# A change to a kernel

A Trainium2 kernel in Tile for eight cores. Each change is traced through the code before it is run; then its result is given, and at the end why.

## The inputs

From the reference program:

~~~python
D_MODEL = 1024
BATCH = 1
SEQ = 1024
DEPTH = 1
DEC_BATCH = 1
DEC_SEQ = 2048
PAST_LEN = 128
FOURIER_GROUPS = 4
FOURIER_GROUP_DIM = 128
FOURIER_WIDTH = FOURIER_GROUPS * FOURIER_GROUP_DIM
N_HEADS = 8
N_KV_HEADS = 2
HEAD_DIM = 64
ATTN_WIDTH = N_HEADS * HEAD_DIM
KV_WIDTH = N_KV_HEADS * HEAD_DIM
WINDOW = 128
BLOCK = 128
N_BUCKETS = 32
MAX_DISTANCE = 128
MIX_WIDTH = FOURIER_WIDTH + ATTN_WIDTH
IN_WIDTH = FOURIER_WIDTH + ATTN_WIDTH + 2 * KV_WIDTH
N_EXPERTS = 16
CAPACITY_FACTOR = 2
D_EXPERT = 1024
EPS = 1e-6
kernel_name = "hybrid_fnet_swa_ec_encoder"
_drawn_inputs = setup_float32
def setup_float32(seed: int = 0) -> dict:
    key = jax.random.key(0)
    ks = jax.random.split(key, 16)
    f32 = jnp.float32
    nrm = lambda k, shape, scale: jax.random.normal(k, shape, f32) * scale
    return {
        "x_prompt": nrm(ks[0], (BATCH, SEQ, D_MODEL), 1.0),
        "x_sample": nrm(ks[1], (DEC_BATCH, DEC_SEQ, D_MODEL), 1.0),
        "w_in": nrm(ks[2], (DEPTH, D_MODEL, IN_WIDTH), D_MODEL ** -0.5),
        "w_fourier": nrm(ks[3], (DEPTH, FOURIER_GROUPS, FOURIER_GROUP_DIM, FOURIER_GROUP_DIM), FOURIER_GROUP_DIM ** -0.5),
        "attn_sink": nrm(ks[4], (DEPTH, N_HEADS), 0.5),
        "rel_bias": nrm(ks[5], (N_BUCKETS, N_HEADS), 0.1),
        "w_out": nrm(ks[6], (DEPTH, MIX_WIDTH, D_MODEL), MIX_WIDTH ** -0.5),
        "norm_mix": 1.0 + nrm(ks[7], (DEPTH, D_MODEL), 0.02),
        "norm_ffn": 1.0 + nrm(ks[8], (DEPTH, D_MODEL), 0.02),
        "w_router": nrm(ks[9], (DEPTH, D_MODEL, N_EXPERTS), D_MODEL ** -0.5),
        "w_gate": nrm(ks[10], (DEPTH, N_EXPERTS, D_MODEL, D_EXPERT), D_MODEL ** -0.5),
        "w_up": nrm(ks[11], (DEPTH, N_EXPERTS, D_MODEL, D_EXPERT), D_MODEL ** -0.5),
        "w_down": nrm(ks[12], (DEPTH, N_EXPERTS, D_EXPERT, D_MODEL), D_EXPERT ** -0.5),
        "norm_final": 1.0 + nrm(ks[13], (D_MODEL,), 0.02),
    }
def setup_float32(seed=0):
    import zlib
    import numpy as np
    out = dict(_drawn_inputs(seed))
    spreads = {}
    factors = {'attn_sink': 8.0,
     'rel_bias': 5.646,
     'norm_mix': 4.055,
     'norm_ffn': 3.86,
     'norm_final': 2.745}
    for name, (base, spread) in spreads.items():
        noise = np.random.default_rng([zlib.crc32(name.encode()), seed]).standard_normal(out[name].shape)
        drawn = base * np.exp(spread * noise) if base else spread * noise
        out[name] = __import__('jax').numpy.asarray(drawn.astype(out[name].dtype))
    for name, factor in factors.items():
        out[name] = (out[name] * factor).astype(out[name].dtype)
    return out
def setup_inputs():
    return {k: jnp.asarray(v).astype(jnp.bfloat16) for k, v in setup_float32(0).items()}
~~~

## The kernel

This version passes the check below. Parts that the changes do not touch are left out, as marked.

~~~python
import ml_dtypes
import numpy as np
import concourse.bass as bass
import concourse.libnrt as libnrt
from concourse import mybir
from concourse.libnrt import PhysicalAddress
from concourse.kernels.custom_comms.operand import get_peer_info
BF = mybir.dt.bfloat16
F16 = mybir.dt.float16
F32 = mybir.dt.float32
U32 = mybir.dt.uint32
AF = mybir.ActivationFunctionType
ALU = mybir.AluOpType
AX = mybir.AxisListType
EPS = 1e-6
NEG = -1e30
GROUPS = [list(range(8))]
KM = 15
NIT = 6
SLO = -127.0
SHI = 1.0
def input_shard_spec():
    e = (None, ("core_a", "core_b", "hbm"), None, None)
    return {"w_gate": e, "w_up": e, "w_down": e}
def t5_bucket(rel):
    ret = np.where(rel > 0, 16, 0)
    n = np.abs(rel)
    large = 8 + (np.log(np.maximum(n, 1).astype(np.float32) / np.float32(8)) / np.float32(np.log(16.0)) * np.float32(8)).astype(np.int32)
    large = np.minimum(large, 15)
    return ret + np.where(n < 8, n, large)
def make_consts():
# ... lines 32 to 49 left out
    same = (q[:, None] == q[None, :]) / np.sqrt(8)
# ... lines 51 to 55 left out
    same = (q8[:, None] == q8[None, :]) / 4.0
# ... lines 57 to 60 left out
    oh = np.zeros((33, 512), np.float32)
    oh[t5_bucket(rel), np.arange(512)] = 1
# ... lines 63 to 69 left out
    c["iota"] = np.tile(np.arange(256), (128, 1)).astype(np.float16)
# ... lines 71 to 93 left out
def kernel(tc, ins, outs):
    nc = tc.nc
    C = make_consts()
    K = {n: nc.inline_tensor(a, name="cst_" + n) for n, a in C.items()}
    pid = nc.partition_id()
    xp, xs = ins["x_prompt"][0], ins["x_sample"][0]
    Hd = [nc.dram_tensor("h_p", [1024, 1024], F16), nc.dram_tensor("h_s", [2048, 1024], F16)]
    Pd = [[nc.dram_tensor("p_p", [1024, 1024], BF)],
          [nc.dram_tensor("p_s0", [2048, 512], BF), nc.dram_tensor("p_s1", [2048, 512], BF)]]
    bd = nc.dram_tensor("bias_d", [8, 512], BF)
# ... lines 104 to 108 left out
    wg0 = ctx.enter_context(tc.sbuf_pool(name="wg0", bufs=1))
    psp = ctx.enter_context(tc.psum_pool(name="ps", bufs=8))
    def ps(shape, dt=F32):
        return psp.tile(shape, dt, tag="bank", name="bank")
    alt = [0]
    def evac(out, in_, eng=None):
        alt[0] += 1
        e = eng or ("v" if alt[0] % 2 else "s")
        if e == "v":
            return nc.vector.tensor_copy(out, in_)
        return nc.scalar.copy(out, in_)
    pacm = tc.sbuf_pool(name="ph1", bufs=1)
    pa = pacm.__enter__()
    def cload(pool, name, shape, dt, src=None, eng=None):
        t = pool.tile(shape, dt, name="c_" + name)
        (eng or nc.sync).dma_start(out=t[:], in_=K[name][:, :] if src is None else src)
        return t
    XC1 = pa.tile([128, 8, 512], BF, name="XCs")
    XS1 = pa.tile([128, 8, 256], BF, name="XSs")
    for _ in range(2):
        pa.tile([128, 8, 384], BF, name="SQ0", tag="SQ", bufs=2)
    for _ in range(2):
        pa.tile([128, 2, 4, 128], F16, name="UV0", tag="UV", bufs=2)
    TW = pa.tile([128, 3, 3, 128], F16, name="TW")
    CW = pa.tile([128, 4, 256], F16, name="CW")
    XS = [pa.tile([128, 8, 128], BF, name="XSp"), XS1]
    ZF = {1: pa.tile([128, 4, 256], F16, name="zfT1"), 0: pa.tile([128, 4, 128], F16, name="zfT0")}
    RBC = {"s1": pa.tile([128, 256], F32, name="rbs1"), "c1": pa.tile([128, 512], F32, name="rbc1"), "s0": pa.tile([128, 128], F32, name="rbs0")}
    Z = pa.tile([128, 512], BF, name="Z")
    WF = pa.tile([128, 4, 128], BF, name="WF")
    XC = [pa.tile([128, 8, 384], BF, name="XCp"), XC1]
    WI = pa.tile([128, 8, 1280], BF, name="WI")
    RBC["c0"] = pa.tile([128, 384], F32, name="rbc0")
    WG = WI[:].bitcast(F16)
    wi = ins["w_in"][0].rearrange("(k p) n -> p k n", p=128)
    def tload(dst, src):
        nc.sync.dma_start_transpose(out=dst, in_=src)
# ... lines 146 to 150 left out
    RB = pa.tile([33, 8], BF, name="RB")
# ... lines 152 to 154 left out
    gm = pa.tile([128, 8], BF, name="gm")
# ... lines 156 to 164 left out
    sink = cp.tile([128, 8], BF, name="sink")
# ... lines 166 to 170 left out
    WO = pb.tile([128, 8, 1024], BF, name="WO", tag="big")
    nc.sync.dma_start(out=WO[:], in_=ins["w_out"][0].rearrange("(k p) n -> p k n", p=128))
    XR = cp.tile([128, 3, 1024], BF, name="XR")
# ... lines 174 to 176 left out
    GF = cp.tile([128, 1024], BF, name="GF")
    nc.sync.dma_start(out=GF[:], in_=ins["norm_ffn"][:, :].to_broadcast([128, 1024]))
    WR = cp.tile([128, 8, 16], BF, name="WR")
# ... lines 180 to 182 left out
    iota = cload(cp, "iota", [128, 256], F16, eng=nc.sync)
    val = cload(cp, "val", [128, 2 * 24 * 4], F16, eng=nc.sync)
    scan = cload(cp, "scan", [128, 96], F32, eng=nc.sync)
    GL = cp.tile([128, 1024], BF, name="GL")
    nc.sync.dma_start(out=GL[:], in_=ins["norm_final"][:].unsqueeze(0).to_broadcast([128, 1024]))
    W = {}
    chain = []
    def bulk(out, in_):
        i = nc.sync.dma_start(out=out, in_=in_)
        if len(chain) >= 2:
            tc.add_manual_dep(i.ins, chain[-2].ins.name, mybir.DependencyInfo(mybir.DependencyClass.Sync, mybir.DependencyReason.DATA), reason="bulk loads in pairs")
        chain.append(i)
    def wload(pool, n, e):
        t = pool.tile([128, 8, 1024], BF, name=f"{n}{e}")
        src = ins["w_" + n][0, e].rearrange("(k p) n -> p k n", p=128)
        for c in range(0, 8, 2):
            bulk(t[:, c:c + 2, :], src[:, c:c + 2, :])
        W[n, e] = t
# ... lines 201 to 205 left out
    epst = cp.tile([128, 1], F32, name="epst")
    nc.vector.memset(epst[:], EPS)
    mhalf = cp.tile([128, 1], F32, name="mhalf")
    nc.vector.memset(mhalf[:], -0.5)
    onesb = pa.tile([128, 128], BF, name="onesb")
    nc.vector.memset(onesb[:], 1.0 / 1024)
    gmf = pa.tile([128, 8], F32, name="gmf")
    nc.vector.tensor_copy(gmf[:], gm[:])
    sinkf = cp.tile([128, 8], F32, name="sinkf")
# ... lines 215 to 217 left out
    bsb = pa.tile([8, 512], BF, name="bsb")
    nc.vector.tensor_copy(bsb[:], pt[:])
    nc.gpsimd.dma_start(out=bd[:, :], in_=bsb[:])
    B1 = pb.tile([128, 8, 384], BF, name="B1", tag="b1")
    src = bd[:, :]
    BQ = pa.tile([128, 8, 384], BF, name="BQ", tag="SQ", bufs=2)
    nc.gpsimd.dma_start(out=BQ[:], in_=bass.AP(tensor=src.tensor, offset=src.offset, ap=[[1, 128], [512, 8], [1, 384]]))
    RTC = {}
    def stats(nm, X, n, tok):
        pt = ps([128, n])
        nt = n // 128
        if tok:
            pt2 = ps([128, 2 * nt])
        for kh in range(2):
            SQ = pa.tile([128, 4, n], BF, name="SQ" + nm, tag="SQ", bufs=2)
            nc.vector.tensor_tensor(SQ[:, 0:2], X[:, 4 * kh:4 * kh + 2], X[:, 4 * kh:4 * kh + 2], ALU.mult)
            nc.scalar.activation(SQ[:, 2:4], X[:, 4 * kh + 2:4 * kh + 4], AF.Square)
            for k in range(4):
                nc.tensor.matmul(pt[:], lhsT=onesb[:], rhs=SQ[:, k, :], start=kh == 0 and k == 0, stop=kh == 1 and k == 3)
            if tok:
                for t in range(nt):
                    for k in range(4):
                        nc.tensor.matmul(pt2[:, kh * nt + t:kh * nt + t + 1], lhsT=SQ[:, k, t * 128:(t + 1) * 128], rhs=onesb[:, 0:1], start=k == 0, stop=k == 3)
        r = RBC[nm]
        nc.scalar.activation(r[:], pt[:], AF.Ln, bias=epst[:])
        nc.scalar.activation(r[:], r[:], AF.Exp, scale=-0.5)
        if tok:
            r = pa.tile([128, nt], F32, name="rt" + nm)
            nc.vector.tensor_copy(r[:], pt2[:, 0:nt])
            nc.vector.tensor_tensor(r[:], r[:], pt2[:, nt:2 * nt], ALU.add)
            nc.scalar.activation(r[:], r[:], AF.Ln, bias=epst[:])
            nc.scalar.activation(r[:], r[:], AF.Exp, scale=-0.5)
            RTC[nm] = r
    stats("s1", XS[1], 256, False)
    stats("c1", XC[1], 512, True)
    for k in range(8):
        if k % 4 == 3:
            nc.gpsimd.tensor_scalar(WG[:, k, :], WI[:, k, :], gmf[:, k:k + 1], 1.0, ALU.mult, ALU.mult)
        else:
            nc.vector.tensor_scalar(WG[:, k, :], WI[:, k, :], gmf[:, k:k + 1], None, ALU.mult)
    for s in range(2):
        pt = ps([128, 512])
# ... lines 260 to 265 left out
    Y = pb.tile([128, 3, 2, 512], F16, name="Y", tag="yy")
    def fourier(seq):
        n = 128 * (1 + seq)
        zfT = ZF[seq]
        for m in range(4):
            pt = ps([128, n])
            for k in range(8):
                nc.tensor.matmul(pt[:], lhsT=WG[:, k, m * 128:(m + 1) * 128], rhs=XS[seq][:, k, :], start=k == 0, stop=k == 7)
            nc.vector.tensor_tensor(zfT[:, m, :], pt[:], RBC[f"s{seq}"][:], ALU.mult)
        for t in range(seq, 1 + 2 * seq):
            l = t - seq
            UV = pa.tile([128, 2, 4, 128], F16, name="UV", tag="UV", bufs=2)
            for gh in range(2):
                pt = ps([128, 2, 2, 128])
                for g2 in range(2):
                    g = gh * 2 + g2
                    nc.tensor.matmul(pt[:, g2].rearrange("p a b -> p (a b)"), lhsT=zfT[:, g, l * 128:(l + 1) * 128], rhs=CW[:, g, :], start=True, stop=True)
                evac(UV[:, :, gh * 2:gh * 2 + 2, :], pt[:].rearrange("p g v d -> p v g d"))
            u = UV[:, 0].rearrange("p g d -> p (g d)")
            v = UV[:, 1].rearrange("p g d -> p (g d)")
            pr = ps([128, 512])
            nc.tensor.matmul(pr[:], lhsT=TW[:, t, 0], rhs=u, start=True, stop=False)
            nc.tensor.matmul(pr[:], lhsT=TW[:, t, 2], rhs=v, start=False, stop=True)
            pi = ps([128, 512])
            nc.tensor.matmul(pi[:], lhsT=TW[:, t, 0], rhs=v, start=True, stop=False)
            nc.tensor.matmul(pi[:], lhsT=TW[:, t, 1], rhs=u, start=False, stop=True)
            evac(Y[:, t, 0, :], pr[:])
            evac(Y[:, t, 1, :], pi[:])
    qT, kT, V = {}, {}, {}
    def qkv(seq):
        nq, nk = (128, 384) if seq == 0 else (256, 512)
        X, rb, rt = XC[seq], RBC[f"c{seq}"], RTC[f"c{seq}"]
        if seq == 0:
            QK = pb.tile([128, 1664], F16, name="QK", tag="g4", bufs=4)
            qT[0] = QK[:, 0:512].rearrange("p (m n) -> p m n", m=4)
            KV = QK[:, 512:1664].rearrange("p (m n) -> p m n", m=3)
        else:
            qT[seq] = pb.tile([128, 4, nq], F16, name=f"qT{seq}", tag="g4", bufs=4)
            KV = pb.tile([128, 3, nk], F16, name=f"KV{seq}", tag="g4", bufs=4)
        kT[seq] = (KV[:, 0, :], KV[:, 2, :])
        V[seq] = KV[:, 1, :].rearrange("p (t d) -> p t d", d=128)
        pt = ps([128, nk])
        for k in range(8):
            nc.tensor.matmul(pt[:], lhsT=WG[:, k, 1024:1152], rhs=X[:, k, :], start=k == 0, stop=k == 7)
        nc.vector.tensor_tensor(kT[seq][0], pt[:], rb[:], ALU.mult)
        nc.scalar.copy(KV[0:64, 2, :], KV[64:128, 0, :])
        nc.scalar.copy(KV[64:128, 2, :], KV[0:64, 0, :])
        yield
        for m in range(4):
            pt = ps([128, nq])
            for k in range(8):
                nc.tensor.matmul(pt[:], lhsT=WG[:, k, 512 + m * 128:640 + m * 128], rhs=X[:, k, 128:128 + nq], start=k == 0, stop=k == 7)
            nc.vector.scalar_tensor_tensor(qT[seq][:, m, :], pt[:], 0.125, rb[:, 128:128 + nq], ALU.mult, ALU.mult)
            yield
        for t in range(nk // 128):
            pt = ps([128, 128])
            for k in range(8):
                nc.tensor.matmul(pt[:], lhsT=X[:, k, t * 128:(t + 1) * 128], rhs=WG[:, k, 1152:1280], start=k == 0, stop=k == 7)
            nc.scalar.activation(V[seq][:, t, :], pt[:], AF.Copy, scale=rt[:, t:t + 1])
            yield
    A = [pb.tile([128, 1, 8, 64], F16, name="Ap"), pb.tile([128, 2, 8, 64], F16, name="As")]
    def attend(seq):
        heads = [(b, h) for b in range(1 + seq) for h in range(8)]
        st = {}
        blk = {}
        def score(i):
            b, h = heads[i]
            if h == 0:
                nm = cp.tile([128, 8], F32, name="nm", tag="nm", bufs=2)
                den = cp.tile([128, 8], F32, name="den", tag="den", bufs=2)
                blk[b] = (nm, den)
            nm, den = blk[b]
            m, par, s = h // 2, h % 2, h // 4
            rows = slice(64 * par, 64 * par + 64)
            ed = {(0, 0): [(0, 0), (1, 256)], (1, 0): [(2, 0)], (1, 1): [(3, 256)]}[seq, b]
            sp = ps([128, 384])
            nc.tensor.matmul(sp[:], lhsT=qT[seq][rows, m, b * 128:(b + 1) * 128], rhs=kT[seq][s ^ par][rows, b * 128:b * 128 + 384], start=True, stop=False)
            for j, (v, c) in enumerate(ed):
                nc.tensor.matmul(sp[:, c:c + 128], lhsT=ident[:], rhs=edge[:, v, :], start=False, stop=j == len(ed) - 1)
            tt = pb.tile([128, 384], F32, name="tt", tag="tt", bufs=3)
            nc.vector.tensor_tensor_reduce(tt[:], sp[:], B1[:, h, :], -1.0, sinkf[:, h:h + 1], ALU.add, ALU.min, accum_out=nm[:, h:h + 1])
            P = pb.tile([128, 384], F16, name="P", tag="P", bufs=4)
            nc.scalar.activation(P[:], tt[:], AF.Exp, bias=nm[:, h:h + 1], scale=-1.0, accum_out=den[:, h:h + 1])
            st[i] = P
        def trans(i):
            P = st.pop(i)
            tp = ps([128, 3, 128], F16)
            for j in range(3):
                nc.tensor.transpose(tp[:, j, :], P[:, j * 128:(j + 1) * 128], ident[:])
            PT = pb.tile([128, 3, 128], F16, name="PT", tag="PT", bufs=3)
            evac(PT[:], tp[:], "s" if i % 8 in (1, 4, 6) else "v")
            st[i, "t"] = PT
        def apply(i):
            b, h = heads[i]
            s = h // 4
            PT = st.pop((i, "t"))
            if h == 0:
                blk[b, "o"] = ps([128, 8, 64])
            op = blk[b, "o"]
            for j in range(3):
                nc.tensor.matmul(op[:, h, :], lhsT=PT[:, j, :], rhs=V[seq][:, b + j, s * 64:s * 64 + 64], start=j == 0, stop=j == 2)
            if h == 7:
                nm, den = blk[b]
                ex = cp.tile([128, 8], F32, name="ex", tag="ex", bufs=2)
                nc.vector.tensor_tensor(ex[:], nm[:], sinkf[:], ALU.subtract)
                nc.scalar.activation(ex[:], ex[:], AF.Exp)
                nc.vector.tensor_tensor(den[:], den[:], ex[:], ALU.add)
                nc.vector.reciprocal(den[:], den[:])
                nc.vector.tensor_tensor(A[seq][:, b], op[:], den[:].unsqueeze(2).to_broadcast([128, 8, 64]), ALU.mult)
        for i in range(len(heads) + 5):
            if i < len(heads):
                score(i)
            if 3 <= i < len(heads) + 3:
                trans(i - 3)
            if i >= 5:
                apply(i - 5)
            yield
    YR = {}
    AR = {}
    def send_y(cc, sem, seq):
        if seq == 0:
            return cc.remote_dma_broadcast_einops(YR[0][:], Y[:, 0].rearrange("p r f -> p (r f)"), remote_sem=sem, rearrange="R (S q) f -> S (R q) f")
        n = 0
        for i in range(2):
            n += cc.remote_dma_broadcast_einops(YR[1][64 * i:64 * i + 64], Y[:, 1 + i].rearrange("p r f -> p (r f)"), remote_sem=sem, rearrange="R (S G q) f -> S (R q) G f", sizes={"G": 2})
        return n
    def send_a(cc, sem, seq):
        return cc.remote_dma_broadcast_einops(AR[seq][:], A[seq][:].rearrange("p t h d -> p (t h d)"), remote_sem=sem, rearrange="R (S q) f -> S (R q) f")
    def send1():
        YR[1] = pb.tile([128, 2, 1024], F16, name="YRs", tag="g4", bufs=4)
        AR[1] = pb.tile([128, 1024], F16, name="ARs")
        with tc.collective(replica_groups=GROUPS, shared_outs=[YR[1][:], AR[1][:]], sems=2, stream="s1") as cc:
            s0, s1 = cc.sems
            i0 = send_y(cc, s0, 1)
            run(attend(1))
            i1 = send_a(cc, s1, 1)
            cc.wait_inc(s0, i0, acquire=[YR[1][:]])
            cc.wait_inc(s1, i1, acquire=[AR[1][:]])
    X1 = cp.tile([128, 3, 1024], F32, name="X1")
    SL = cp.tile([128, 3, 2, 16], F32, name="SL")
    ssx = cp.tile([128, 3, 2], F32, name="ssx")
    RS = [cp.tile([128, 8, 2, 2], F32, name="RSp"), cp.tile([128, 8, 4, 2], F32, name="RSs")]
    H2 = {}
    def rstd_of(ss, out):
        nc.gpsimd.tensor_scalar(out, ss, 1.0 / 1024, EPS, ALU.mult, ALU.add)
        nc.gpsimd.tensor_tensor(out, out, mhalf[:], ALU.pow)
    MTs, PJ = {}, {}
    def warm(n):
        pt = ps([128, 512])
        for _ in range(n):
            nc.tensor.matmul(pt[:], lhsT=ident[:], rhs=WO[:, 0, 0:512], start=True, stop=True)
    def mid_y(seq):
        nt = 1 + seq
        N = 128 * nt
        MT = pb.tile([128, 8, N], F16, name="MT", tag="MT")
        MTs[seq] = MT
        for m in range(4):
            pt = ps([128, N])
            for G in range(nt):
                if seq == 0:
                    o = pt[:]
                    ys = [YR[0][:, r * 512 + m * 128:r * 512 + m * 128 + 128] for r in range(2)]
                    ds = [d2[:, r * 128:(r + 1) * 128] for r in range(2)]
                else:
                    o = pt[:].rearrange("p (x q) -> p x q", q=16)[:, :, 8 * G:8 * G + 8]
                    ys = [YR[1][:, G, r * 512 + m * 128:r * 512 + m * 128 + 128] for r in range(2)]
                    ds = [d2[:, 256 + r * 128:256 + (r + 1) * 128].rearrange("p (x q) -> p x q", q=8) for r in range(2)]
                for r in range(2):
                    nc.tensor.matmul(o, lhsT=ys[r], rhs=ds[r], start=r == 0, stop=r == 1)
            evac(MT[:, m, :], pt[:], "s" if seq == 0 else None)
            if m % 2:
                yield
        for i in range(nt):
            for n in range(2):
                pt = ps([128, 512])
                for k in range(4):
                    nc.tensor.matmul(pt[:], lhsT=MT[:, k, i * 128:(i + 1) * 128], rhs=WO[:, k, n * 512:(n + 1) * 512], start=k == 0, stop=False)
                nc.tensor.matmul(pt[:], lhsT=ident[:], rhs=XR[:, seq + i, n * 512:(n + 1) * 512], start=False, stop=False)
                PJ[seq, i, n] = pt
                yield
    def mid_a(seq):
        nt = 1 + seq
        MT = MTs[seq]
# ... lines 449 to 455 left out
        for i in range(nt):
            t = seq + i
            for n in range(2):
# ... lines 459 to 462 left out
                junk = pb.tile([128, 512], BF, name="junk_s", tag="tt", bufs=3)
                nc.scalar.activation(junk[:], pt[:], AF.Square, accum_out=ssx[:, t, n:n + 1])
                yield
            rs = cp.tile([128, 1], F32, name="rsx", tag="rsx", bufs=2)
# ... lines 467 to 469 left out
            H2[t] = cp.tile([128, 1024], F16, name="H2", tag="H2", bufs=2)
# ... lines 471 to 475 left out
        for i in range(nt):
# ... lines 477 to 480 left out
            hT = pb.tile([128, 8, 128], F16, name="h2T", tag="h2T", bufs=2)
# ... lines 482 to 486 left out
        for i in range(nt):
# ... lines 488 to 491 left out
            mx = cp.tile([128, 1], F32, name="lmx", tag="lmx", bufs=2)
            nc.vector.reduce_max(mx[:], lg[:], axis=AX.X)
            sh = cp.tile([128, 16], F32, name="lsh", tag="lsh", bufs=2)
            nc.vector.tensor_scalar(sh[:], lg[:], mx[:], None, ALU.subtract)
            e = cp.tile([128, 16], F32, name="lex", tag="lex", bufs=2)
            sm = cp.tile([128, 1], F32, name="lsm", tag="lsm", bufs=2)
            nc.scalar.activation(e[:], sh[:], AF.Exp, accum_out=sm[:])
            ls = cp.tile([128, 1], F32, name="lls", tag="lls", bufs=2)
# ... lines 500 to 511 left out
        yield
    def send_rs(cc, sem, seq):
        nt = 1 + seq
        return cc.remote_dma_broadcast_einops(RS[seq][:], SL[:, seq:seq + nt].rearrange("p t v (S e) -> p (t v) S e", S=8), remote_sem=sem, rearrange="R p t S e -> S p R t e")
    def send_h(cc, sem, seq):
        nt = 1 + seq
        n = 0
        for i in range(nt):
            o = Hd[seq][:, :].rearrange("(r t p) f -> t r p f", r=8, t=nt)[i]
            n += cc.remote_dma_broadcast_einops(o, H2[seq + i][:], remote_sem=sem, repeat="R p f -> S R p f")
        return n
    GT, IX = {}, {}
    p3 = cp
    def topk(seq):
        nt = 1 + seq
        ncol = 8 * nt
        cap = 128 * nt
        n = f"{seq}"
        s = p3.tile([128, 2, ncol], F32, name="s" + n)
        nc.vector.tensor_copy(s[:].rearrange("p e (t r) -> p e t r", t=nt), RS[seq][:].rearrange("p r (t v) e -> p e t r v", v=2)[:, :, :, :, 0])
        lo = p3.tile([128, 2], F32, name="lo" + n)
        nc.vector.memset(lo[:], SLO)
        hi = p3.tile([128, 2], F32, name="hi" + n)
        T = [p3.tile([128, KM], F32, name=f"T{e}", tag=f"T{e}") for e in range(2)]
        base = p3.tile([128, 2, KM], F32, name="base", tag="base")
        M = [p3.tile([128, KM, ncol], F16, name=f"M{e}", tag=f"M{e}") for e in range(2)]
        cnt = [p3.tile([128, KM], F32, name=f"cnt{e}", tag=f"cnt{e}") for e in range(2)]
        mst = p3.tile([128, 2], F32, name="mst", tag="mst")
        def stp(it):
            return steps[:, it * 2 * KM:(it + 1) * 2 * KM].rearrange("p (e m) -> p e m", e=2)
        for e in range(2):
            nc.vector.tensor_scalar(T[e][:], stp(0)[:, e], SLO, None, ALU.add)
        for it in range(NIT):
# ... lines 545 to 549 left out
            if it == 1:
                v0 = 0 if seq == 0 else 64
                vt = val[:, v0:v0 + 8 * ncol].rearrange("p (e c v) -> p e c v", e=2, v=4)
                gx = p3.tile([128, 2, ncol], F32, name="gx" + n)
                nc.vector.tensor_copy(gx[:].rearrange("p e (t r) -> p e t r", t=nt), RS[seq][:].rearrange("p r (t v) e -> p e t r v", v=2)[:, :, :, :, 1])
                nc.vector.tensor_copy(vt[:, :, :, 2], gx[:])
                nc.vector.tensor_tensor(vt[:, :, :, 3], gx[:], vt[:, :, :, 2], ALU.subtract)
            yield
            pts = [ps([128, KM, ncol]) for e in range(2)]
            for e in range(2):
                nc.tensor.matmul(pts[e][:].rearrange("p a b -> p (a b)"), lhsT=pfx[:, 384:512], rhs=M[e][:].rearrange("p m c -> p (m c)"), start=True, stop=True)
            for e in range(2):
                nc.vector.tensor_reduce(cnt[e][:], pts[e][:], axis=AX.X, op=ALU.add)
            for e in range(2):
                nc.vector.tensor_scalar(cnt[e][:], cnt[e][:], cap - 0.5, 0.0, ALU.is_ge, ALU.add, accum_out=mst[:, e:e + 1])
            if it < NIT - 1:
                for e in range(2):
                    nc.vector.scalar_tensor_tensor(T[e][:], mst[:, e:e + 1].to_broadcast([128, KM]), step, base[:, e], ALU.mult, ALU.add)
            nc.vector.scalar_tensor_tensor(lo[:], mst[:], step, lo[:], ALU.mult, ALU.add)
        nc.vector.tensor_scalar(hi[:], lo[:], step, None, ALU.add)
        sel = p3.tile([128, 2, 2, ncol], F16, name="sel" + n)
        inc = p3.tile([128, 2, 2, ncol], F32, name="inc" + n)
        ge = p3.tile([128, 2, ncol], F32, name="ge" + n)
        nc.vector.tensor_tensor(sel[:, 0], s[:], hi[:].unsqueeze(2).to_broadcast([128, 2, ncol]), ALU.is_ge)
        nc.vector.tensor_tensor(ge[:], s[:], lo[:].unsqueeze(2).to_broadcast([128, 2, ncol]), ALU.is_ge)
        nc.vector.tensor_tensor(sel[:, 1], ge[:], sel[:, 0], ALU.subtract)
        sc = scan[:, 0:32] if seq == 0 else scan[:, 32:96]
        nc.vector.tensor_tensor_scan(inc[:].rearrange("p a e c -> p (a e c)"), sc, sel[:].rearrange("p a e c -> p (a e c)"), 0.0, ALU.mult, ALU.add)
        exc = p3.tile([128, 2, 2, ncol], F16, name="exc" + n)
        nc.vector.tensor_tensor(exc[:], inc[:], sel[:], ALU.subtract)
        tot = p3.tile([128, 4], F16, name="tot" + n)
        nc.vector.tensor_copy(tot[:], inc[:].rearrange("p a e c -> p (a e) c")[:, :, ncol - 1])
        yield
        pt = ps([128, 4 * ncol + 4])
        nc.tensor.matmul(pt[:, 4 * ncol:4 * ncol + 4], lhsT=pfx[:, 384:512], rhs=tot[:], start=True, stop=True)
        pv = pt[:, 0:4 * ncol].rearrange("p (a c) -> p a c", a=4)
        nc.tensor.matmul(pv, lhsT=pfx[:, 128:256], rhs=exc[:].rearrange("p a e c -> p (a e) c"), start=True, stop=False)
        nc.tensor.matmul(pv, lhsT=pfx[:, 256:384], rhs=sel[:].rearrange("p a e c -> p (a e) c"), start=False, stop=False)
        nc.tensor.matmul(pv, lhsT=pfx[:, 0:128], rhs=tot[:].unsqueeze(2).to_broadcast([128, 4, ncol]), start=False, stop=True)
        pos = p3.tile([128, 4 * ncol + 4], F32, name="pos" + n)
        nc.vector.tensor_copy(pos[:], pt[:])
        pg = pos[:, 0:2 * ncol].rearrange("p (e c) -> p e c", e=2)
        pe = pos[:, 2 * ncol:4 * ncol].rearrange("p (e c) -> p e c", e=2)
        ng = pos[:, 4 * ncol:4 * ncol + 2].unsqueeze(2).to_broadcast([128, 2, ncol])
        nc.vector.tensor_tensor(pe, pe, ng, ALU.add)
        nc.vector.tensor_tensor(pg, pg, pe, ALU.subtract)
        nc.vector.tensor_tensor(pg, pg, sel[:, 0], ALU.mult)
        nc.vector.tensor_tensor(pe, pe, pg, ALU.add)
        nc.vector.tensor_scalar(ge[:], ge[:], -4096.0, 4096.0, ALU.mult, ALU.add)
        nc.vector.tensor_tensor(pe, pe, ge[:], ALU.add)
        yield
        npool = 2 * seq
        ohp = {}
        for e in range(2):
            for c in range(ncol - npool, ncol):
                oh = pb.tile([128, cap], F16, name="ohp", tag="P", bufs=4)
                nc.gpsimd.tensor_scalar(oh[:], iota[:, 0:cap], pe[:, e, c:c + 1], 0.0, ALU.is_equal, ALU.add)
                ohp[e, c] = oh
        for e in range(2):
            pts = [ps([128, 4]) for _ in range(nt)]
            for c in range(ncol):
                if (e, c) in ohp:
                    oh = ohp[e, c]
                else:
                    oh = p3.tile([128, cap], F16, name="oh", tag="oh", bufs=4)
                    nc.vector.tensor_scalar(oh[:], iota[:, 0:cap], pe[:, e, c:c + 1], None, ALU.is_equal)
                for q in range(nt):
                    nc.tensor.matmul(pts[q][:], lhsT=oh[:, q * 128:(q + 1) * 128], rhs=vt[:, e, c, :], start=c == 0, stop=c == ncol - 1)
                if c % 8 == 7:
                    yield
            for q in range(nt):
                g4 = p3.tile([128, 4], F32, name=f"g4_{seq}{e}{q}")
                nc.vector.tensor_copy(g4[:], pts[q][:])
                ix = p3.tile([128, 1], U32, name=f"ix_{seq}{e}{q}")
                nc.vector.scalar_tensor_tensor(ix[:], g4[:, 0:1], 128.0, g4[:, 1:2], ALU.mult, ALU.add)
                gt = p3.tile([128, 1], F32, name=f"gt_{seq}{e}{q}")
                nc.vector.tensor_tensor(gt[:], g4[:, 2:3], g4[:, 3:4], ALU.add)
                IX[seq, e, q] = ix
                GT[seq, e, q] = gt
            gather(seq, e)
    HT = {}
    XT = {}
    FF = []
    XE = []
    def gather(seq, e):
        for q in range(1 + seq):
            i = {(1, 0, 0): 0, (1, 0, 1): 1, (0, 0, 0): 2, (1, 1, 0): 3, (1, 1, 1): 4, (0, 1, 0): 5}[seq, e, q]
            if i % 3 == 0:
                XE.append(pb.tile([128, 3, 1024], F16, name="XE", tag="b1" if i else "yy"))
            xe = XE[i // 3][:, i % 3, :]
            nc.gpsimd.indirect_dma_start(out=xe, out_offset=None, in_=Hd[seq][:, :], in_offset=bass.IndirectOffsetOnAxis(ap=IX[seq, e, q][:, 0:1], axis=0))
            XT[seq, e, q] = xe
    def gateup(seq, e):
        nt = 1 + seq
        N = 128 * nt
        if seq == 0:
            XH = pb.tile([128, 2, 8, N], F16, name="XH", tag="MT")
            xT = XH[:, 0]
        else:
            xT = pb.tile([128, 8, N], F16, name="xT", tag="g4", bufs=4)
        for q in range(nt):
            xe = XT[seq, e, q]
            pt = ps([128, 8, 128], F16)
            for k in range(8):
                nc.tensor.transpose(pt[:, k, :], xe[:, k * 128:(k + 1) * 128], ident[:])
            evac(xT[:, 0:4, q * 128:(q + 1) * 128], pt[:, 0:4], "s")
            evac(xT[:, 4:8, q * 128:(q + 1) * 128], pt[:, 4:8], "v")
        if seq == 0:
            hT = XH[:, 1].bitcast(BF)
        else:
            hT = pb.tile([128, 8, N], BF, name="hidT", tag="g4", bufs=4)
        pend = []
        def act(f, pg, pu):
            sg = pb.tile([128, N], F32, name="sg", tag="tt", bufs=3)
            nc.scalar.activation(sg[:], pg[:], AF.Silu)
            nc.vector.tensor_tensor(hT[:, f, :], sg[:], pu[:], ALU.mult)
        HT[seq, e] = hT
        yield
        for f in range(8):
            pg = ps([128, N])
            for k in range(8):
                nc.tensor.matmul(pg[:], lhsT=W["gate", e][:, k, f * 128:(f + 1) * 128], rhs=xT[:, k, :], start=k == 0, stop=k == 7)
            yield
            pu = ps([128, N])
            for k in range(8):
                nc.tensor.matmul(pu[:], lhsT=W["up", e][:, k, f * 128:(f + 1) * 128], rhs=xT[:, k, :], start=k == 0, stop=k == 7)
            if pend:
                act(*pend.pop())
            pend.append((f, pg, pu))
            yield
        act(*pend.pop())
    def down(seq, e, half):
        w = 1024 if seq == 0 else 512
        prev = None
        for q in range(1 + seq):
            if seq == 0:
                ye = pb.tile([128, w], BF, name="ye", tag="junk")
            else:
                ye = pb.tile([128, w], BF, name="ye", tag="P", bufs=4)
            for n in range(w // 512):
                pt = ps([128, 512])
                c = half * 512 + n * 512
                for f in range(8):
                    nc.tensor.matmul(pt[:], lhsT=HT[seq, e][:, f, q * 128:(q + 1) * 128], rhs=W["down", e][:, f, c:c + 512], start=f == 0, stop=f == 7)
                    if f == 3:
                        yield
                nc.scalar.activation(ye[:, n * 512:n * 512 + 256], pt[:, 0:256], AF.Copy, scale=GT[seq, e, q][:])
                nc.vector.tensor_scalar(ye[:, n * 512 + 256:(n + 1) * 512], pt[:, 256:512], GT[seq, e, q][:], None, ALU.mult)
            i = nc.gpsimd.indirect_dma_start(out=Pd[seq][half][:, :], out_offset=bass.IndirectOffsetOnAxis(ap=IX[seq, e, q][:, 0:1], axis=0), in_=ye[:], in_offset=None, compute_op=ALU.add)
            if prev is not None:
                tc.declare_no_dep(i.ins, prev.ins, reason="one expert's slots name distinct rows")
            prev = i
            yield
    def partials(cc, sems, seq, half, MO):
        nt = 1 + seq
        D = Pd[seq][half][:, :]
        for t in range(nt):
            if seq == 0:
                inc = cc.remote_dma_broadcast_einops(MO[:, t], D, remote_sem=sems[t], rearrange="R (S p) f -> S p R f")
            else:
                inc = cc.remote_dma_broadcast_einops(MO[:, t], D.rearrange("(S t p) f -> t S p f", S=8, t=nt)[t], remote_sem=sems[t], rearrange="R S p f -> S p R f")
            cc.wait_inc(sems[t], inc, acquire=[MO[:, t]])
    def fold(seq, half, MO, t):
        w = 1024 // (1 + seq)
        for n in range(w // 512):
            pt = ps([128, 512])
            for r in range(8):
                nc.tensor.matmul(pt[:], lhsT=ident[:], rhs=MO[:, t, r, n * 512:(n + 1) * 512], start=r == 0, stop=r == 7)
            c = half * 512 + n * 512
            last = nc.vector.tensor_tensor(X1[:, seq + t, c:c + 512], X1[:, seq + t, c:c + 512], pt[:], ALU.add)
            junk = pb.tile([128, 512], BF, name="junk3", tag="junk")
            nc.scalar.activation(junk[:], X1[:, seq + t, c:c + 512], AF.Square, accum_out=ssf[:, seq + t, c // 512:c // 512 + 1])
        return last
    ssf = cp.tile([128, 3, 2], F32, name="ssf")
    def final(t):
        rs = cp.tile([128, 1], F32, name="rsf", tag="rsx", bufs=2)
        nc.vector.tensor_tensor(rs[:], ssf[:, t, 0:1], ssf[:, t, 1:2], ALU.add)
        rstd_of(rs[:], rs[:])
        FO = cp.tile([128, 1024], BF, name="FO", tag="H2", bufs=2)
        nc.vector.scalar_tensor_tensor(FO[:], X1[:, t, :], rs[:], GL[:], ALU.mult, ALU.mult)
        return FO
    def store(t, F, r, cs=slice(0, 1024)):
        if t == 0:
            o = outs[0][0].rearrange("(h S q) d -> S h q d", h=8, S=8)[r]
        else:
            o = outs[1][0].rearrange("(h i S q) d -> i S h q d", h=8, i=2, S=8)[t - 1, r]
        return (nc.scalar if r % 2 and t == 2 else nc.sync).dma_start(out=o[:, :, cs], in_=F[:, r, cs])
    def to_rank0(cc, sems, F, FO, wait):
        for arm in tc.SwitchCoreId([mybir.EngineType.Pool]):
            r = arm.logical % 8
            pas = [PhysicalAddress.from_phys(libnrt.logical_to_physical_core_id(arm.logical - r + q, arm.node_id_4), node_id=arm.node_id_4) for q in range(8)]
            pi = get_peer_info(arm.pa, pas[0])
            for n in range(2):
                c = slice(n * 512, (n + 1) * 512)
                cc.remote_dma(F[:, r, c], FO[:, c], remote_sem=sems[n], pid=pi.peer_pid, routing_id=pi.peer_routing_id, dma_engine_mask=pi.peer_dma_mask)
            if r == 0 and wait:
                n = sum(bin(get_peer_info(q, pas[0]).peer_dma_mask).count("1") for q in pas)
                for i, w in enumerate(cc.sems[4:8]):
                    cc.wait_inc(w, n, acquire=[FF[i // 2][:, :, (i % 2) * 512:(i % 2) * 512 + 512]])
    def run(g, n=None):
        c = 0
        while n is None or c < n:
            try:
                next(g)
            except StopIteration:
                return False
            c += 1
        return True
    def lim(g, n):
        for _ in range(n):
            if not run(g, 1):
                return
            yield
    def weave(*gs):
        live = [[g, a, 0.0] for g, a in gs]
        while live:
            for it in list(live):
                it[2] += it[1]
                while it[2] >= 1:
                    it[2] -= 1
                    if not run(it[0], 1):
                        live.remove(it)
                        break
    fourier(1)
    run(qkv(1))
    send1()
    stats("s0", XS[0], 128, False)
    stats("c0", XC[0], 384, True)
    run(mid_y(1))
    fourier(0)
    ET = mybir.EngineType
    with tc.manual_schedule(engines={ET.PE, ET.DVE, ET.Activation, ET.Pool}):
        YR[0] = pb.tile([128, 1024], F16, name="YRp")
        AR[0] = pb.tile([128, 512], F16, name="ARp")
        with tc.collective(replica_groups=GROUPS, shared_outs=[YR[0][:], AR[0][:], RS[0][:], RS[1][:], Hd[0][:, :], Hd[1][:, :]], sems=6, stream="s2") as cc:
            sy, sa, sr0, sh0, sr1, sh1 = cc.sems
            ny = send_y(cc, sy, 0)
            qk = qkv(0)
            ma = mid_a(1)
            run(ma, 3)
            weave((ma, 1.0), (qk, 0.9))
            pacm.__exit__(None, None, None)
            pw = ctx.enter_context(tc.sbuf_pool(name="pw", bufs=1, reuse_waits="tile"))
            for e in range(2):
                for n in ("gate", "up", "down"):
                    if (n, e) not in W:
                        wload(pw, n, e)
            nr1 = send_rs(cc, sr1, 1)
            nh1 = send_h(cc, sh1, 1)
            at = attend(0)
            run(at, 4)
            cc.wait_inc(sr1, nr1, acquire=[RS[1][:]])
            cc.wait_inc(sh1, nh1, acquire=[Hd[1][:, :]])
            t1 = topk(1)
            weave((lim(t1, 6), 1.0), (at, 1.6))
            na = send_a(cc, sa, 0)
            cc.wait_inc(sy, ny, acquire=[YR[0][:]])
            cc.wait_inc(sa, na, acquire=[AR[0][:]])
            def mid0():
                yield from mid_y(0)
                yield from mid_a(0)
                nr0 = send_rs(cc, sr0, 0)
                nh0 = send_h(cc, sh0, 0)
                cc.wait_inc(sr0, nr0, acquire=[RS[0][:]])
                cc.wait_inc(sh0, nh0, acquire=[Hd[0][:, :]])
            weave((t1, 1.0), (mid0(), 1.5))
            def moe1():
                yield from gateup(1, 0)
                yield from down(1, 0, 0)
                yield from down(1, 0, 1)
            m1 = moe1()
            run(m1, 2)
            weave((m1, 1.0), (topk(0), 0.5))
    if True:
        g11 = gateup(1, 1)
        run(g11, 5)
        for e in range(2):
            run(gateup(0, e))
            run(down(0, e, 0))
        run(g11, 2)
        F = [pw.tile([128, 8, 1024], BF, name="F1", tag="up0"), pw.tile([128, 8, 1024], BF, name="F2", tag="down0")]
        FF.extend(F)
        for f in F:
            for c in range(0, 8, 2):
                (nc.vector if c % 4 else nc.gpsimd).memset(f[:, c:c + 2], 0.0)
        MP = pb.tile([128, 1, 8, 1024], BF, name="MP", tag="big")
        with tc.collective(replica_groups=GROUPS, shared_outs=[MP[:]], sems=1, stream="s0") as cc:
            partials(cc, cc.sems, 0, 0, MP)
        run(g11, 8)
        fold(0, 0, MP, 0)
        FO = final(0)
        FP = pb.tile([128, 8, 1024], BF, name="FP", tag="big")
        with tc.collective(replica_groups=GROUPS, shared_outs=[FP[:]], sems=1, stream="s0") as cc:
            inc = cc.remote_dma_broadcast_einops(FP[:], FO[:], remote_sem=cc.sems[0], repeat="R p f -> S p R f")
            cc.wait_inc(cc.sems[0], inc, acquire=[FP[:]])
        run(g11)
        MO = [wg0.tile([128, 2, 8, 512], BF, name="MO0", tag="gate0"), pw.tile([128, 2, 8, 512], BF, name="MO1", tag="gate1")]
        with tc.collective(replica_groups=GROUPS, shared_outs=[MO[0][:], MO[1][:], F[0][:], F[1][:]], sems=8, stream="s1") as cc:
            run(down(1, 1, 0))
            partials(cc, cc.sems[0:2], 1, 0, MO[0])
            run(down(1, 1, 1))
            partials(cc, cc.sems[2:4], 1, 1, MO[1])
            for t in range(2):
                anchor = fold(1, 0, MO[0], t)
            for r in range(8):
                i = store(0, FP, r)
                tc.add_manual_dep(i.ins, anchor.ins.name, mybir.DependencyInfo(mybir.DependencyClass.Sync, mybir.DependencyReason.DATA), reason="leave the queue to the exchanges")
            for t in range(2):
                fold(1, 1, MO[1], t)
                FO = final(1 + t)
                to_rank0(cc, cc.sems[4 + 2 * t:6 + 2 * t], F[t], FO, t == 1)
        for t in range(2):
            for n in range(2):
                for r in range(8):
                    store(1 + t, F[t], r, slice(n * 512, n * 512 + 512))
    ctx.close()
~~~

## The check

Each version is built for the chip and then run in the instruction-level simulator with its race detector on. The run must end, and the outputs must be finite and agree with the reference within bounds. A version can fail by a data race, a semaphore race, a deadlock, NaN or inf, wrong values, a read of memory that it has not written, or a refusal by the build. The simulator fills memory that was never written with NaN and refuses most reads of bytes that still belong to an earlier tile. Tile gives a tile its slot at its first write; tiles of one tag take their slots in the order in which the code first writes them, while other ready work may be reordered; a deadlock over slots is found when the kernel is built.

## Change 1, to the kernel above

~~~diff
--- before.py
+++ after.py
@@ -272,6 +272,7 @@
             for k in range(8):
                 nc.tensor.matmul(pt[:], lhsT=WG[:, k, m * 128:(m + 1) * 128], rhs=XS[seq][:, k, :], start=k == 0, stop=k == 7)
             nc.vector.tensor_tensor(zfT[:, m, :], pt[:], RBC[f"s{seq}"][:], ALU.mult)
+            yield
         for t in range(seq, 1 + 2 * seq):
             l = t - seq
             UV = pa.tile([128, 2, 4, 128], F16, name="UV", tag="UV", bufs=2)
@@ -281,6 +282,7 @@
                     g = gh * 2 + g2
                     nc.tensor.matmul(pt[:, g2].rearrange("p a b -> p (a b)"), lhsT=zfT[:, g, l * 128:(l + 1) * 128], rhs=CW[:, g, :], start=True, stop=True)
                 evac(UV[:, :, gh * 2:gh * 2 + 2, :], pt[:].rearrange("p g v d -> p v g d"))
+            yield
             u = UV[:, 0].rearrange("p g d -> p (g d)")
             v = UV[:, 1].rearrange("p g d -> p (g d)")
             pr = ps([128, 512])
@@ -291,6 +293,7 @@
             nc.tensor.matmul(pi[:], lhsT=TW[:, t, 1], rhs=u, start=False, stop=True)
             evac(Y[:, t, 0, :], pr[:])
             evac(Y[:, t, 1, :], pi[:])
+            yield
     qT, kT, V = {}, {}, {}
     def qkv(seq):
         nq, nk = (128, 384) if seq == 0 else (256, 512)
@@ -607,16 +610,19 @@
                 ohp[e, c] = oh
         for e in range(2):
             pts = [ps([128, 4]) for _ in range(nt)]
-            for c in range(ncol):
-                if (e, c) in ohp:
-                    oh = ohp[e, c]
-                else:
-                    oh = p3.tile([128, cap], F16, name="oh", tag="oh", bufs=4)
-                    nc.vector.tensor_scalar(oh[:], iota[:, 0:cap], pe[:, e, c:c + 1], None, ALU.is_equal)
-                for q in range(nt):
-                    nc.tensor.matmul(pts[q][:], lhsT=oh[:, q * 128:(q + 1) * 128], rhs=vt[:, e, c, :], start=c == 0, stop=c == ncol - 1)
-                if c % 8 == 7:
-                    yield
+            for c in range(0, ncol, 4):
+                ohs = []
+                for j in range(c, c + 4):
+                    if (e, j) in ohp:
+                        oh = ohp[e, j]
+                    else:
+                        oh = p3.tile([128, cap], F16, name="oh", tag="oh", bufs=4)
+                        nc.vector.tensor_scalar(oh[:], iota[:, 0:cap], pe[:, e, j:j + 1], None, ALU.is_equal)
+                    ohs.append(oh)
+                yield
+                for j in range(4):
+                    for q in range(nt):
+                        nc.tensor.matmul(pts[q][:], lhsT=ohs[j][:, q * 128:(q + 1) * 128], rhs=vt[:, e, c + j, :], start=c + j == 0, stop=c + j == ncol - 1)
             for q in range(nt):
                 g4 = p3.tile([128, 4], F32, name=f"g4_{seq}{e}{q}")
                 nc.vector.tensor_copy(g4[:], pts[q][:])
@@ -661,8 +667,13 @@
         pend = []
         def act(f, pg, pu):
             sg = pb.tile([128, N], F32, name="sg", tag="tt", bufs=3)
-            nc.scalar.activation(sg[:], pg[:], AF.Silu)
-            nc.vector.tensor_tensor(hT[:, f, :], sg[:], pu[:], ALU.mult)
+            if (seq, e) == (1, 0):
+                nc.scalar.activation(sg[:], pg[:], AF.Tanh, scale=0.5)
+                nc.vector.scalar_tensor_tensor(sg[:], sg[:], 1.0, pg[:], ALU.add, ALU.mult)
+                nc.vector.scalar_tensor_tensor(hT[:, f, :], sg[:], 0.5, pu[:], ALU.mult, ALU.mult)
+            else:
+                nc.scalar.activation(sg[:], pg[:], AF.Silu)
+                nc.vector.tensor_tensor(hT[:, f, :], sg[:], pu[:], ALU.mult)
         HT[seq, e] = hT
         yield
         for f in range(8):
@@ -728,12 +739,12 @@
         FO = cp.tile([128, 1024], BF, name="FO", tag="H2", bufs=2)
         nc.vector.scalar_tensor_tensor(FO[:], X1[:, t, :], rs[:], GL[:], ALU.mult, ALU.mult)
         return FO
-    def store(t, F, r, cs=slice(0, 1024)):
+    def store(t, F, r, k, cs=slice(0, 1024)):
         if t == 0:
-            o = outs[0][0].rearrange("(h S q) d -> S h q d", h=8, S=8)[r]
+            o = outs[0][0].rearrange("(h S q) d -> h q S d", h=8, S=8)
         else:
-            o = outs[1][0].rearrange("(h i S q) d -> i S h q d", h=8, i=2, S=8)[t - 1, r]
-        return (nc.scalar if r % 2 and t == 2 else nc.sync).dma_start(out=o[:, :, cs], in_=F[:, r, cs])
+            o = outs[1][0].rearrange("(h i S q) d -> i h q S d", h=8, i=2, S=8)[t - 1]
+        return (nc.scalar if r % 8 and t == 2 else nc.sync).dma_start(out=o[:, :, r:r + k, cs], in_=F[:, r:r + k, cs])
     def to_rank0(cc, sems, F, FO, wait):
         for arm in tc.SwitchCoreId([mybir.EngineType.Pool]):
             r = arm.logical % 8
@@ -770,80 +781,81 @@
                     if not run(it[0], 1):
                         live.remove(it)
                         break
-    fourier(1)
+    run(fourier(1))
     run(qkv(1))
     send1()
     stats("s0", XS[0], 128, False)
     stats("c0", XC[0], 384, True)
     run(mid_y(1))
-    fourier(0)
     ET = mybir.EngineType
     with tc.manual_schedule(engines={ET.PE, ET.DVE, ET.Activation, ET.Pool}):
         YR[0] = pb.tile([128, 1024], F16, name="YRp")
         AR[0] = pb.tile([128, 512], F16, name="ARp")
         with tc.collective(replica_groups=GROUPS, shared_outs=[YR[0][:], AR[0][:], RS[0][:], RS[1][:], Hd[0][:, :], Hd[1][:, :]], sems=6, stream="s2") as cc:
             sy, sa, sr0, sh0, sr1, sh1 = cc.sems
-            ny = send_y(cc, sy, 0)
-            qk = qkv(0)
-            ma = mid_a(1)
-            run(ma, 3)
-            weave((ma, 1.0), (qk, 0.9))
+            run(mid_a(1))
+            nr1 = send_rs(cc, sr1, 1)
+            nh1 = send_h(cc, sh1, 1)
+            cc.wait_inc(sr1, nr1, acquire=[RS[1][:]])
+            cc.wait_inc(sh1, nh1, acquire=[Hd[1][:, :]])
+            def ph0():
+                yield from fourier(0)
+                yield from qkv(0)
+            p0, t1 = ph0(), topk(1)
+            run(p0, 4)
+            weave((lim(t1, 8), 1.0), (p0, 1.6))
             pacm.__exit__(None, None, None)
             pw = ctx.enter_context(tc.sbuf_pool(name="pw", bufs=1, reuse_waits="tile"))
             for e in range(2):
                 for n in ("gate", "up", "down"):
                     if (n, e) not in W:
                         wload(pw, n, e)
-            nr1 = send_rs(cc, sr1, 1)
-            nh1 = send_h(cc, sh1, 1)
+            run(t1)
+            ny = send_y(cc, sy, 0)
+            cc.wait_inc(sy, ny, acquire=[YR[0][:]])
             at = attend(0)
-            run(at, 4)
-            cc.wait_inc(sr1, nr1, acquire=[RS[1][:]])
-            cc.wait_inc(sh1, nh1, acquire=[Hd[1][:, :]])
-            t1 = topk(1)
-            weave((lim(t1, 6), 1.0), (at, 1.6))
+            run(at, 5)
+            g10 = gateup(1, 0)
+            run(g10, 1)
+            weave((lim(g10, 10), 1.0), (at, 1.0))
             na = send_a(cc, sa, 0)
-            cc.wait_inc(sy, ny, acquire=[YR[0][:]])
             cc.wait_inc(sa, na, acquire=[AR[0][:]])
-            def mid0():
-                yield from mid_y(0)
-                yield from mid_a(0)
-                nr0 = send_rs(cc, sr0, 0)
-                nh0 = send_h(cc, sh0, 0)
-                cc.wait_inc(sr0, nr0, acquire=[RS[0][:]])
-                cc.wait_inc(sh0, nh0, acquire=[Hd[0][:, :]])
-            weave((t1, 1.0), (mid0(), 1.5))
-            def moe1():
-                yield from gateup(1, 0)
+            weave((g10, 1.0), (mid_y(0), 1.0))
+            def dn10():
                 yield from down(1, 0, 0)
                 yield from down(1, 0, 1)
-            m1 = moe1()
-            run(m1, 2)
-            weave((m1, 1.0), (topk(0), 0.5))
+            d10 = dn10()
+            nc.scalar.preload_act_table_set("natural_log_exp_and_others")
+            weave((d10, 1.0), (mid_a(0), 1.0))
+            nr0 = send_rs(cc, sr0, 0)
+            nh0 = send_h(cc, sh0, 0)
+            cc.wait_inc(sr0, nr0, acquire=[RS[0][:]])
+            cc.wait_inc(sh0, nh0, acquire=[Hd[0][:, :]])
+            g11 = gateup(1, 1)
+            run(g11, 3)
+            tk = topk(0)
+            weave((lim(g11, 14), 1.0), (lim(tk, 8), 0.6))
+            run(tk)
     if True:
-        g11 = gateup(1, 1)
-        run(g11, 5)
         for e in range(2):
             run(gateup(0, e))
             run(down(0, e, 0))
-        run(g11, 2)
         F = [pw.tile([128, 8, 1024], BF, name="F1", tag="up0"), pw.tile([128, 8, 1024], BF, name="F2", tag="down0")]
         FF.extend(F)
         for f in F:
             for c in range(0, 8, 2):
                 (nc.vector if c % 4 else nc.gpsimd).memset(f[:, c:c + 2], 0.0)
+        run(g11)
         MP = pb.tile([128, 1, 8, 1024], BF, name="MP", tag="big")
         with tc.collective(replica_groups=GROUPS, shared_outs=[MP[:]], sems=1, stream="s0") as cc:
             partials(cc, cc.sems, 0, 0, MP)
-        run(g11, 8)
+        MO = [wg0.tile([128, 2, 8, 512], BF, name="MO0", tag="gate0"), pw.tile([128, 2, 8, 512], BF, name="MO1", tag="gate1")]
         fold(0, 0, MP, 0)
         FO = final(0)
         FP = pb.tile([128, 8, 1024], BF, name="FP", tag="big")
         with tc.collective(replica_groups=GROUPS, shared_outs=[FP[:]], sems=1, stream="s0") as cc:
             inc = cc.remote_dma_broadcast_einops(FP[:], FO[:], remote_sem=cc.sems[0], repeat="R p f -> S p R f")
             cc.wait_inc(cc.sems[0], inc, acquire=[FP[:]])
-        run(g11)
-        MO = [wg0.tile([128, 2, 8, 512], BF, name="MO0", tag="gate0"), pw.tile([128, 2, 8, 512], BF, name="MO1", tag="gate1")]
         with tc.collective(replica_groups=GROUPS, shared_outs=[MO[0][:], MO[1][:], F[0][:], F[1][:]], sems=8, stream="s1") as cc:
             run(down(1, 1, 0))
             partials(cc, cc.sems[0:2], 1, 0, MO[0])
@@ -851,8 +863,8 @@
             partials(cc, cc.sems[2:4], 1, 1, MO[1])
             for t in range(2):
                 anchor = fold(1, 0, MO[0], t)
-            for r in range(8):
-                i = store(0, FP, r)
+            for r in range(0, 8, 4):
+                i = store(0, FP, r, 4)
                 tc.add_manual_dep(i.ins, anchor.ins.name, mybir.DependencyInfo(mybir.DependencyClass.Sync, mybir.DependencyReason.DATA), reason="leave the queue to the exchanges")
             for t in range(2):
                 fold(1, 1, MO[1], t)
@@ -860,6 +872,6 @@
                 to_rank0(cc, cc.sems[4 + 2 * t:6 + 2 * t], F[t], FO, t == 1)
         for t in range(2):
             for n in range(2):
-                for r in range(8):
-                    store(1 + t, F[t], r, slice(n * 512, n * 512 + 512))
+                for r in range(0, 8, 4):
+                    store(1 + t, F[t], r, 4, slice(n * 512, n * 512 + 512))
     ctx.close()
~~~

### Trace

1. The hunks, in the diff's order.
- `fourier` becomes a generator: four yields over `m`, two per `t`. It touches `zfT`, `UV`, `Y`, PSUM banks.
- `topk` builds one-hots in groups of four (tag `oh`, bufs=4) with a yield before the matmuls.
- `act` for (1, 0) uses Tanh and two `scalar_tensor_tensor` (tag `tt`, banks `pg`, `pu`).
- `store` writes `k` blocks per DMA.
- The middle section is reordered: `mid_a(1)`, sends of RS/Hd 1, `fourier(0)` and `qkv(0)` woven with `topk(1)`, weights, `run(t1)`, then `send_y(0)`, `attend(0)`, `gateup(1, 0)`, `mid_y(0)`, `down(1, 0)`, `mid_a(0)`, `topk(0)`, part of `g11`. Tags `yy`, `b1`, `g4`, `P`, `MT`.
- The tail: `run(g11)` before MP, `MO` made earlier, stores in steps of 4.

2. Generator `fourier`. `run(fourier(1))` exhausts it. `ph0` for seq 0 yields 4 + 1 + 1 = 6 times, then `qkv(0)` yields 1 + 4 + 3 = 8, total 14. `run(p0, 4)` takes four; `weave` keeps `p0` live until `run` returns False, so all pa reads (`WG`, `XC`, `RBC`) are issued before `pacm.__exit__`. No pa tile is named later by `topk`, since `p3 = cp`. This closes.

3. `topk` groups. For seq 1, ncol = 16 and c = 0, 4, 8, 12. First trip: four `oh` writes fill four slots, yield, eight matmuls read them. Trip c=4 waits on those matmuls, which stand earlier on PE. Last trip, c=12: j=12, 13 new, j=14, 15 from `ohp` (npool = 2). Start is at c + j == 0, stop at 15. Can four slots starve? No: each group's matmuls precede the next group's writes. `ohp` holds 2 × 2 = 4 tiles of `P`; attend(1) is finished and attend(0) starts after `run(t1)`, so they get slots and are freed by the matmuls.

4. Where `lim(t1, 8)` stops. Yields: six in the NIT loop, one after `tot`, one after the last `pe` update. The eighth is the one before `npool`. So `ohp`, the one-hot loops and both `gather` calls run in `run(t1)`.

5. `act`: tanh(0.5x)+1, times x, times 0.5, times `pu` equals silu(x)·u. Each vector op has one PSUM tensor input (`pg` or `pu`) and `sg` in SBUF, which respects the one-PSUM-input limit that the Trainium skill gives. Legal and equal in value.

6. `store`: the old view fixed S=r and wrote `F[:, r]` as (h, q, d); the new one slices S to r..r+3 with (h, q, S, d) from `F[:, r:r+4]`. r = 0 and 4 cover all eight S. Element order matches.

7. `gather` inside `run(t1)`. Program order at e=0: `i = 0`, so `XE.append(pb.tile([128, 3, 1024], F16, name="XE", tag="b1" if i else "yy"))` takes tag `yy`. The other tile of `yy` is `Y = pb.tile([128, 3, 2, 512], F16, name="Y", tag="yy")`. Both are 6144 bytes per partition. XE's first write is the `nc.gpsimd.indirect_dma_start(out=xe, ...)` for (1, 0, 0), so it needs Y's slot unless the tag has a second one. The line that opens `pb` is left out; tags that need more slots state it at the tile (`bufs=4`, `bufs=3`), and `yy` states nothing, as do `MT` and `big`, so one slot is the reading that fits.

8. Is Y finished by then? Its readers are `send_y(cc, s0, 1)` for `Y[:, 1 + i]`, done in `send1`, and `send_y(cc, sy, 0)` for `Y[:, 0]`. In the old order `ny = send_y(cc, sy, 0)` was the first statement inside the collective, far before `topk(1)`. Now it reads:
`run(t1)`
`ny = send_y(cc, sy, 0)`
So the gather that needs Y's slot stands before the send that is Y's last reader. A release depends on every accessor, so XE cannot be given the slot until that send has been made.

9. Can the send pass the gather? The block is under `tc.manual_schedule(engines={ET.PE, ET.DVE, ET.Activation, ET.Pool})`, which fixes Pool's order as written. The gather is on `nc.gpsimd`. Remote sends also appear to be issued from Pool: `to_rank0` wraps its `cc.remote_dma` calls in `tc.SwitchCoreId([mybir.EngineType.Pool])`. With both on Pool the gather waits for Y's release and the send is behind the gather: a cycle. The printed lines do not name the engine of `remote_dma_broadcast_einops`; were it another queue, the send could run once `fourier(0)` has filled `Y[:, 0]`.

10. The same question for `b1`. `gather(1, 1)` has i=3 and takes B1's slot; `attend(0)`'s `score` reads `B1[:, h, :]` after `run(t1)`. Here the reads are on DVE, and DVE's remaining `topk(1)` work does not wait on a gather. PE runs five scores, then `run(g10, 1)` transposes `XT[1, 0, q]`, needing only `gather(1, 0)`. `gather(1, 1)` would hold Pool until the eighth score, and nothing in `attend(0)` uses Pool. So B1 alone delays and does not close a cycle; but the e=0 gather of step 9 already stops Pool.

11. Consequence of the `yy` cycle: `g10`'s transposes of XE on PE never start, and `attend(0)` beyond the fifth score, which follows them on PE, stops too.

12. Remaining places. `g4`: first four are KV1, qT1, YRs, QK; (1, 0) xT and hidT follow attend(1)'s tiles, (1, 1) ones follow YRs (read in `mid_y(1)`) and QK (read in `attend(0)`); all readers precede in program order. PSUM: `PJ` for seq 0 holds 2 banks, `g10` at most 4, one or two for `mid_y(0)`: within 8. `g11`: 3 + 14 = 17 yields, its last `act` holds two banks through `gateup(0, e)`, which needs four, and `run(g11)` ends it before `MO[1]` takes `gate1`. `F` takes `up0` and `down0` after their last readers. The inside of `mid_a` is partly left out and not judged.

13. Weighing. The arithmetic, one-hot grouping, stores and the other tags close. The fault that stands is XE over `yy`: first written before `send_y(cc, sy, 0)`, Y's last reader, with Pool's order fixed. It does not depend on timing, only on the tag having one slot and the send sitting on Pool, both indicated by printed lines. The forecast is a deadlock over slots, found at the build.

Verdict before the run: it deadlocks (chance of passing: 8 in 100).

### Result

The version deadlocked.

~~~text
concourse.bass_interp.DeadlockException: Deadlock detected!
Tile MP_2827 (needed by I-2829, InstRemoteDMABroadcastHostgenTriggerAnt from kernel.py::850) is waiting for a slot of tag 'big' of pool 'mid' (bufs=1); all of that tag's slots are held by WO_175.
Tile F1_2814 (needed by I-2816, InstMemset from kernel.py::847) is waiting for a slot of tag 'up0' of pool 'pw' (bufs=1); all of that tag's slots are held by up0_1320.
Tile XE_1427 (needed by I-1430, InstDMACopy from kernel.py::646) is waiting for a slot of tag 'yy' of pool 'mid' (bufs=1); all of that tag's slots are held by Y_343.
Tile F2_2815 (needed by I-2820, InstMemset from kernel.py::847) is waiting for a slot of tag 'down0' of pool 'pw' (bufs=1); all of that tag's slots are held by down0_1325.
If the tiles on a line above must be live at the same time, raise bufs= for their tag or give some of them another tag.
Core 0, ins I-1432, InstRegisterMove from kernel.py::646 deadlocked waiting for instruction I-1430, InstDMACopy from kernel.py::646 to start in instruction I-1432
Core 0, ins I-1433, InstDMACopy from kernel.py::646 deadlocked waiting for instruction I-1432, InstRegisterMove from kernel.py::646 to start in instruction I-1433
Core 0, ins I-1515, InstRemoteDMABroadcastHostgenTriggerAnt from kernel.py::390 deadlocked waiting for instruction I-1514, InstDMACopy from kernel.py::646 to start in instruction I-1515
Core 0, ins I-1516, InstRemoteWaitInc from kernel.py::815 deadlocked waiting for instruction I-1515, InstRemoteDMABroadcastHostgenTriggerAnt from kernel.py::390 to complete in instruction I-1516
Core 0, ins I-1573, InstMatmult from kernel.py::660 deadlocked waiting for instruction I-1430, InstDMACopy from kernel.py::646 to complete in instruction I-1573
Core 0, ins I-1574, InstMatmult from kernels/tile_own
~~~

## Trying a fix

Steps 7 to 9 found this fault: XE_1427, written by gather I-1430, needs the one slot of `yy` that Y_343 holds, while broadcast I-1515 waits behind gather I-1514. `F1_2814`, `F2_2815` and `MP_2827` likely only stand downstream. `send_y(cc, sy, 0)` must precede `run(t1)`. The message is cut.

~~~diff
--- before.py
+++ after.py
@@ -811,7 +811,7 @@
                     if (n, e) not in W:
                         wload(pw, n, e)
-            run(t1)
             ny = send_y(cc, sy, 0)
             cc.wait_inc(sy, ny, acquire=[YR[0][:]])
+            run(t1)
             at = attend(0)
             run(at, 5)
~~~

The weave exhausts `p0`, so `Y[:, 0]` is written before the send, and Y's last reader now precedes the first gather. The wait declares a count. `gather(1, 1)` still needs B1's slot and holds Pool through the eight scores of `attend(0)`, but those scores use no Pool work and `gateup(1, 0)` needs only earlier gathers. Left-out lines or a race in the reordered middle remain the risk. Chance of passing: 77 in 100.

The patched version was refused by the build.

~~~text
ValueError: Unable to balance aps with more than 3 dims for APs out_0 and FP_2865 with shapes [8, 16, 4, 1024] and [128, 4, 1, 1024]; aps [[131072, 8], [1024, 16], [16384, 4], [1, 1024]] and [[8192, 128], [1024, 4], [1, 1], [1, 1024]]
Generated at kernel.py:747
ant_traceback:   File "test.py", line 546, in test_kernel
_ret = kernel(tc, ins, outs)
File "kernel.py", line 867, in kernel
i = store(0, FP, r, 4)
File "kernel.py", line 747, in store
return (nc.scalar if r % 8 and t == 2 else nc.sync).dma_start(out=o[:, :, r:r + k, cs], in_=F[:, r:r + k, cs])
[cut]
~~~

### A second try, on top of the first

The deadlock over slots is gone; a refusal that it hid now shows. `store(0, FP, r, 4)` pairs `[[131072, 8], [1024, 16], [16384, 4], [1, 1024]]` in DRAM with `FP[:, r:r + 4]`. Rows of `h` lie 128 apart, rows of `q` 1 and blocks of `S` 16, so `h` and `q` cannot merge around the inserted `S`, and the row makes a fourth dimension where three are allowed. The change's four-block view set this off. The calls for `F[t]` carry the same slip: there `h` steps 256 rows, `q` 1 and `S` 16. A store has to fix one of the three indices. Fixing `S` gives `h`, `q` and the row, the form that passed in the original kernel, with the same number of transfers as fixing `h`. The view, the engine choice and both call loops go back to it; the other parts of the change stay.

~~~diff
--- before.py
+++ after.py
@@ -740,10 +740,10 @@
         nc.vector.scalar_tensor_tensor(FO[:], X1[:, t, :], rs[:], GL[:], ALU.mult, ALU.mult)
         return FO
-    def store(t, F, r, k, cs=slice(0, 1024)):
+    def store(t, F, r, cs=slice(0, 1024)):
         if t == 0:
-            o = outs[0][0].rearrange("(h S q) d -> h q S d", h=8, S=8)
+            o = outs[0][0].rearrange("(h S q) d -> S h q d", h=8, S=8)[r]
         else:
-            o = outs[1][0].rearrange("(h i S q) d -> i h q S d", h=8, i=2, S=8)[t - 1]
-        return (nc.scalar if r % 8 and t == 2 else nc.sync).dma_start(out=o[:, :, r:r + k, cs], in_=F[:, r:r + k, cs])
+            o = outs[1][0].rearrange("(h i S q) d -> i S h q d", h=8, i=2, S=8)[t - 1, r]
+        return (nc.scalar if r % 2 and t == 2 else nc.sync).dma_start(out=o[:, :, cs], in_=F[:, r, cs])
     def to_rank0(cc, sems, F, FO, wait):
         for arm in tc.SwitchCoreId([mybir.EngineType.Pool]):
@@ -864,6 +864,6 @@
             for t in range(2):
                 anchor = fold(1, 0, MO[0], t)
-            for r in range(0, 8, 4):
-                i = store(0, FP, r, 4)
+            for r in range(8):
+                i = store(0, FP, r)
                 tc.add_manual_dep(i.ins, anchor.ins.name, mybir.DependencyInfo(mybir.DependencyClass.Sync, mybir.DependencyReason.DATA), reason="leave the queue to the exchanges")
             for t in range(2):
@@ -873,5 +873,5 @@
         for t in range(2):
             for n in range(2):
-                for r in range(0, 8, 4):
-                    store(1 + t, F[t], r, 4, slice(n * 512, n * 512 + 512))
+                for r in range(8):
+                    store(1 + t, F[t], r, slice(n * 512, n * 512 + 512))
     ctx.close()
~~~

Each store again has `h`, `q` and one contiguous row on the DRAM side, as in the version that passed, and eight values of `r` cover all blocks. Every store of `FP` still gets the anchor dependency, so no new order arises. The build has now passed the point of the slot deadlock. What remains is a race or a wrong value in the reordered middle, which no run has yet reached. Chance of passing: 84 in 100.

The patched version passed the check.

The patched version passed the check and was not run on a chip. The move of `send_y` cures the slot cycle and gives up nothing that the change needs. The restored stores cure the build's refusal and give up the four-block transfers; they were run only together with the move. "A store has to fix one of the three indices" leaves out no printed place, since both call loops were mended. The hold of Pool over tag `b1` stays.

## Why change 1 failed

A tile gets its slot at its first write, and the old tile gives it up only after its last access, here a read. Under `manual_schedule` with Pool listed, Pool keeps the written order, so on a one-slot tag the old tile's last send has to stand before the new tile's first gather. That a slot goes to a tile at its first write is in the check's text. That Pool keeps the written order is read from the `manual_schedule` line and borne out by the message, in which send I-1515 waits for gather I-1514 to start. The original kernel sent `Y[:, 0]` before `topk(1)` was even created.

The second fault has its own rule, from the build's message: the access patterns of one DMA have to balance within three dimensions. The original `store` fixed `S` with `[r]` and kept to `h`, `q` and the row.

On a chip. The build stops while the instructions are being ordered, so no program exists and nothing reaches a chip.

The trace in hindsight. The forecast was right, and for the real cause. Steps 7 to 9 decided it: `XE` over `Y`, the send moved behind `run(t1)`, and Pool's fixed order.

Step 7's single slot was a reading, since the line that opens `pb` is left out; the message gives `bufs=1`. Step 9 left the engine of the broadcast open; the message settles that the send stands behind the gathers.

Step 10's `b1` doubt stays closed: the patched version keeps that order and passed.

Step 6 compared the order of the elements and did not count dimensions, so step 13's "stores" that "close" was wrong: the build refused the four-block view once the deadlock was gone.

One slip, without effect: step 8's "was the first statement inside the collective"; the unpacking of `cc.sems` comes first, the send second. Step 1 omits the new `preload_act_table_set`, which no step examined; the patched version passed with it in place.

To carry over. When sends and gathers are reordered under a fixed engine order, list for each tag the last access to the tile whose slot is reused and the first write of the tile that takes it. That access must not wait for that write, either by standing behind it on an engine with a fixed order or through other work that does. When one DMA is made to cover more blocks, count the dimensions that cannot merge as well as the order of the elements.
